# A change to a kernel

A Trainium2 kernel in raw Bass. Each change is traced through the code before it is run; then its result is given, and at the end why.

## The inputs

From the reference program:

~~~python
D_MODEL = 1024
BATCH = 1
SEQ = 512
DEPTH = 1
HEAD_DIM = 64
FOX_HEADS = 8
SB_HEADS = 4
POOL_GROUPS = 4
POOL_WINDOWS = (2, 4, 8, 16)
POOL_GROUP_DIM = 64
FOX_W = FOX_HEADS * HEAD_DIM
SB_W = SB_HEADS * HEAD_DIM
POOL_W = POOL_GROUPS * POOL_GROUP_DIM
D_MIX = FOX_W + POOL_W + SB_W
Q_BLOCK = 128
EPS = 1e-6
NEG = -1e30
IN_SPLITS = (
    FOX_W, FOX_W, FOX_W, FOX_W,
    FOX_HEADS,
    POOL_W, POOL_W,
    SB_W, SB_W, SB_W, SB_W,
)
D_IN = sum(IN_SPLITS)
DEPTH_2 = 2
N_A_LAYERS = DEPTH_2 // 2
N_B_LAYERS = DEPTH_2 - N_A_LAYERS
M_HEADS = 4
M_DV = D_MODEL // M_HEADS
M_DK = M_DV // 2
M_CHUNK = 64
GATE_CAP = 15.0
M_QK_W = M_HEADS * M_DK
M_V_W = M_HEADS * M_DV
M_IN_COLS = 2 * M_QK_W + 2 * M_V_W + 2 * M_HEADS
M_SPLITS = [M_QK_W, 2 * M_QK_W, 2 * M_QK_W + M_V_W, 2 * M_QK_W + 2 * M_V_W, 2 * M_QK_W + 2 * M_V_W + M_HEADS]
A_HEAD_DIM = 64
A_Q_HEADS = D_MODEL // A_HEAD_DIM
A_KV_HEADS = 4
A_GROUP = A_Q_HEADS // A_KV_HEADS
WINDOW = 128
PLE_DIM = 256
def setup_inputs(seed=0):
    out = dict(first_inputs(seed))
    for name, value in second_inputs(seed + 1).items():
        if name != "x":
            out[name + "_2"] = value
    return out
def setup_inputs(seed=0):
    import zlib
    import numpy as np
    out = dict(_drawn_inputs(seed))
    spreads = {}
    factors = {'norm_g': 4.388,
     'q_norm_g': 31.036,
     'k_norm_g': 26.308,
     'pool_scale': 22.882,
     'a_b_igate_2': 200.0,
     'a_head_norm_g_2': 200.0,
     'kv_b_2': 8.0,
     'b_b_q_2': 47.857,
     'b_sinks_2': 8.0,
     'b_b_o_2': 4.247,
     'ple_b_gate_2': 8.0,
     'a_b_fgate_2': 8.0}
    for name, (base, spread) in spreads.items():
        noise = np.random.default_rng([zlib.crc32(name.encode()), seed]).standard_normal(out[name].shape)
        drawn = base * np.exp(spread * noise) if base else spread * noise
        out[name] = __import__('jax').numpy.asarray(drawn.astype(out[name].dtype))
    for name, factor in factors.items():
        out[name] = (out[name] * factor).astype(out[name].dtype)
    return out
~~~

## The kernel

This version passes the check below. Parts that the changes do not touch are left out, as marked.

~~~python
from contextlib import ExitStack
import numpy as np
import concourse.bass as bass
from concourse import mybir
F32 = mybir.dt.float32
F32R = mybir.dt.float32r
I32 = mybir.dt.int32
BF16 = mybir.dt.bfloat16
ACT = mybir.ActivationFunctionType
ALU = mybir.AluOpType
P = 128
T = 512
NT = T // P
D = 1024
KD = D // P
D_FF = 4 * D
HALF_FF = D_FF // 2 // P
HD = 64
FOX_HEADS, SB_HEADS, POOL_GROUPS = 8, 4, 4
M_HEADS, M_DK, M_DV = 4, 128, 256
Q_HEADS = 16
POOL_WINDOWS = (2, 4, 8, 16)
PAD = POOL_WINDOWS[-1]
ROPE_DIM, ROPE_THETA = 16, 500000.0
# ... lines 25 to 31 left out
ACC = 4
PACKED_AT = {0: 0, 1: T, 3: T + 3 * P, 2: 2 * T}
# ... lines 34 to 44 left out
    def __init__(self, first, tiles, per_tile, act_before, dve_before, reader):
        self.first, self.tiles, self.per_tile, self.reader = first, tiles, per_tile, reader
        self.blocks = int(tiles * per_tile)
        self.last = first + self.blocks
        self.act_before, self.dve_before = act_before, dve_before
        self.before = act_before if reader == "act" else dve_before
# ... lines 51 to 62 left out
    half = ROPE_DIM // 2
# ... lines 64 to 90 left out
    at, cols = {}, []
    for name, a in parts.items():
        a = np.asarray(a, np.float32)
        at[name] = (sum(x.shape[1] for x in cols), a.shape[1])
        cols.append(a)
    return at, np.ascontiguousarray(np.concatenate(cols, 1))
CONST_AT, CONSTANTS = constant_columns()
# ... lines 98 to 102 left out
PARAM_AT = {}
for _name, _width in PARAM_WIDTHS:
    PARAM_AT[_name] = (sum(w for _, w in PARAM_AT.values()), _width)
N_PARAMS = sum(w for _, w in PARAM_WIDTHS)
Q_ORDER = [(2 * g + half) * 4 + j for g in range(2) for j in range(4) for half in range(2)]
# ... lines 108 to 121 left out
def early(i, n):
    return isinstance(i, int) and i < n
def build(nc, x, weights, constants, params, positions, ple_in, out):
    with ExitStack() as ctx:
        def sb(name, shape, dt=F32, where=ctx):
            return where.enter_context(nc.sbuf_tensor(name, shape, dt))
        def sem(name):
            return ctx.enter_context(nc.semaphore(name))
        X = sb("X", [P, KD, T])
# ... lines 131 to 135 left out
        CONST = sb("CONST", [P, CONSTANTS.shape[1]])
        PARAM = sb("PARAM", [P, N_PARAMS])
        SUM, SQSUM = sb("SUM", [P, T]), sb("SQSUM", [P, T])
        SQ = sb("SQ", [P, 2, T])
        MEAN, RSTD = sb("MEAN", [P, T]), sb("RSTD", [P, T])
# ... lines 141 to 152 stand in the diff
            PX = sb("PX", [P, 2, PAD + T], F32, part)
            V1 = sb("V1", [P, NT, 6, P], F32, part)
            with ExitStack() as sub:
                POS_I = sb("POS_I", [1, T], I32, sub)
                POS_F = sb("POS_F", [1, T], F32, sub)
                ANG, TURN = sb("ANG", [P, T], F32, sub), sb("TURN", [P, T], F32, sub)
# ... lines 159 to 172 stand in the diff
                ATT = sb("ATT", [P, 2, PACKED], F32, sub)
                SP_T = sb("SP_T", [P, 2, PACKED], F32, sub)
        with ExitStack() as part:
            MQK = sb("MQK", [P, 8, T], F32, part)
# ... lines 177 to 179 left out
            DEC = sb("DEC", [P, M_HEADS, PACKED], F32, part)
            STATS = sb("STATS", [P, M_HEADS, NT, 6], F32, part)
            AGGR = sb("AGGR", [P, M_HEADS, NT, 2], F32, part)
            with ExitStack() as sub:
                MG = sb("MG", [36, 3, T], F32, sub)
                ROWS = sb("ROWS", [M_HEADS, 4, T], F32, sub)
        with ExitStack() as part:
# ... lines 187 to 193 stand in the diff
            H_hi = sb("H_hi", [P, HALF_FF, T], F32R, part)
            H_lo = sb("H_lo", [P, HALF_FF, T], F32R, part)
            RELU = sb("RELU", [P, 2, T], F32, part)
            with ExitStack() as sub:
                SQR = sb("SQR", [P, 2, T], F32, sub)
# ... lines 199 to 202 left out
        PS = ctx.enter_context(nc.psum_tensor("PS", [P, 8, T], F32))
        def const(name, width=None, row=slice(None), skip=0):
            at, full = CONST_AT[name]
            return CONST[row, at + skip:at + skip + (width or full)]
        def param(name, i=0, rows=slice(None)):
            at = PARAM_AT[name][0]
# ... lines 209 to 224 left out
        centred, normed, x_ready = sem("centred"), sem("normed"), sem("x_ready")
        act_own, dve_own = sem("act_own"), sem("dve_own")
# ... lines 227 to 233 stand in the diff
        proj_part = sem("proj_part")
        pos_float, pos_wide = sem("pos_float"), sem("pos_wide")
        angle_ready, angle_done = sem("angle_ready"), sem("angle_done")
        qk_sq, qk_ms, qk_sd, qk_normed = sem("qk_sq"), sem("qk_ms"), sem("qk_sd"), sem("qk_normed")
        fox_soft, fox_rows, fox_gates_in = sem("fox_soft"), sem("fox_rows"), sem("fox_gates_in")
        pooled, pool_done = sem("pooled"), sem("pool_done")
        sb_scored, sb_soft, sb_sp1, sb_sp, sb_summed, sb_att, sb_weighed = (
            sem("sb_" + n) for n in ("scored", "soft", "sp1", "sp", "summed", "att", "weighed"))
        m_tanh, m_capped, m_soft, m_log_f, m_shifted, m_rows, m_cols_turned, m_cols = (
            sem("m_" + n) for n in ("tanh", "capped", "soft", "log_f", "shifted", "rows", "cols_turned", "cols"))
        m_spread, m_dec, m_scored, m_w, m_weighed, m_den_read, m_var, m_sd, m_normed, m_turned = (
            sem("m_" + n) for n in ("spread", "dec", "scored", "w", "weighed", "den_read", "var", "sd", "normed", "turned"))
# ... lines 246 to 253 stand in the diff
                self.sink_in = sem(name + "_sink_in")
# ... lines 255 to 274 stand in the diff
            return flat[:, 0:PACKED] if j is None else flat[:, PACKED_AT[j] + skip:PACKED_AT[j] + T - j * P]
        def packed(buffer, slot, j=None, skip=0, width=None):
            if j is None:
                return buffer[:, slot, :]
            at = PACKED_AT[j] + skip
# ... lines 280 to 284 left out
        TURNED_BANK = [0, 1, 2, 4, 5, 3, 6, 7]
        def mixed1(k):
            return QK[:, k, :] if not isinstance(k, int) or k < 4 else G1[:, k, :]
        H2F = MQK[:].rearrange("p a t -> p (a t)").rearrange("p (h i c) -> p h i c", h=M_HEADS, i=NT)
        class Own:
            def __init__(self, eng, s):
                self.eng, self.s, self.n = eng, s, 0
                self.loop, self.start, self.per = None, 0, 0
# ... lines 293 to 295 left out
            def wait(self):
                n = self.n
                if self.loop is not None:
                    n = self.start + (self.n - self.start) + self.loop * self.per
                self.eng.wait_ge(self.s, n)
            def enter(self, loop, per):
                self.loop, self.start, self.per = loop, self.n, per
            def leave(self, rounds):
                assert self.n - self.start == self.per, (self.n - self.start, self.per)
                self.n = self.start + rounds * self.per
                self.loop = None
        A_STAGE = {n: i for i, n in enumerate(["norm", "mixed1", "x1", "mixed2", "ln0", "ln1", "ple0", "mixed3",
                                               "ln2", "ln3"])}
# ... lines 309 to 348 left out
        def _(pe):
# ... lines 350 to 401 left out
            def turn_values(phase, at):
                ph = PLAN[phase]
                def turn(i):
# ... lines 405 to 407 left out
                    for t in range(NT):
                        mm = pe.transpose(PS[:, beside_bank(i), t * P:t * P + P], SQ[:, i % 2, t * P:t * P + P],
# ... lines 410 to 415 left out
            def norm_columns(source, at):
                for t in range(NT):
                    mm = pe.matmul(PS[:, 5, at + t:at + t + 1], source[:, t * P:t * P + P], const("mean", 1), start=True,
# ... lines 419 to 428 left out
            def head_norm(i):
# ... lines 430 to 432 left out
                if i >= 2:
# ... lines 434 to 503 stand in the diff
                    at = PARAM_AT["w_pool"][0] + c * P
                    pe.matmul(PS[:, 6 + c, :], PARAM[:, at:at + P], POOLED[:, c, :], start=True,
                              stop=True).then_inc(pool_done, 1)
            def stick_scores(h):
                if h == 1:
                    pe.wait_ge(mix_ready, KD + FOX_HEADS // 2)
                elif h >= 2:
                    pe.wait_ge(sb_att, h - 1)
                for j in range(NT):
                    mm = pe.matmul(packed_scores(h, j), SBK[:, h // 2, j * P:j * P + P], SBQ[:, h, j * P:T],
                                   start=j != 3, stop=True, skip_group_check=True)
                mm.then_inc(sb_scored, 1)
            def stick_breaking():
                def sums(h, tiles=range(NT)):
                    pe.wait_ge(sb_sp, NT * (h + 1))
                    for j in tiles:
# ... lines 520 to 524 left out
                        mm = pe.matmul(packed_scores(h, j)[:, 0:P], IDENT_B[:], BEFORE_B[:], start=False, stop=True,
# ... lines 526 to 528 left out
                def gate(i):
                    ph = PLAN["late1"]
                    slot = (ph.first + i) % W_SLOTS
                    pe.wait_ge(w_lo, ph.first + i + 1)
                    if i:
                        pe.wait_ge(by_act, ph.before + i)
                    for k in range(KD):
                        w = slice(k * P, k * P + P)
                        pe.matmul(PS[:, 7, :], W_hi[:, slot, w], A_hi[:, k, :], start=k == 0, stop=False)
                        pe.matmul(PS[:, 7, :], W_lo[:, slot, w], A_hi[:, k, :], start=False, stop=False)
                        done = pe.matmul(PS[:, 7, :], W_hi[:, slot, w], A_lo[:, k, :], start=False, stop=k == KD - 1)
                    done.then_inc(block_done, 1)
                def weigh(h):
                    c, half = h // 2, slice(h % 2 * HD, h % 2 * HD + HD)
                    pe.wait_ge(sb_att, h + 1)
                    for j in range(NT):
# ... lines 545 to 551 stand in the diff
                weigh(0)
                stick_scores(2)
                sums(1, range(1, NT))
                gate(0)
# ... lines 556 to 564 left out
            def memory_columns():
                pe.wait_ge(v_ready, 14)
                pe.wait_ge(m_rows, 1)
                for t in range(NT):
                    for r in range(2):
                        mm = pe.transpose(PS[:, 6, (t * 2 + r) * M_HEADS:(t * 2 + r + 1) * M_HEADS],
# ... lines 571 to 586 left out
                def scores(h):
                    if h:
                        pe.wait_ge(m_w, h)
                    for j in range(NT):
                        mm = pe.matmul(packed_scores(1, j), MQK[:, 2 * h + 1, j * P:j * P + P], MQK[:, 2 * h, j * P:T],
                                       start=j != 3, stop=True, skip_group_check=True)
                    mm.then_inc(m_scored, 1)
# ... lines 594 to 634 left out
            def project(l, i):
# ... lines 636 to 643 left out
                for k in range(2):
# ... lines 645 to 648 left out
                    mm = pe.matmul(PS[:, i % ACC, :], W_hi[:, slot, w], P_lo[:, k, :], start=False, stop=k == 1)
# ... lines 650 to 669 left out
            from_a("sbpool1", "norm")
# ... lines 671 to 687 stand in the diff
            from_a("qk2", "x1")
# ... lines 689 to 695 left out
            pe.wait_ge(mix_ready, 2 * KD + WOVEN)
# ... lines 697 to 702 left out
            def turn_behind_rope(i):
                pe.wait_ge(roped, 10)
# ... lines 705 to 720 stand in the diff
            embed(1)
        @block.scalar
        def _(act):
            own = Own(act, act_own)
            held, tables = [0], [8]
            def sums(phase, step):
                ph = PLAN[phase]
                def tile(i, j):
                    act.wait_ge(block_done, (i + 1) * int(ph.per_tile) + ph.first)
# ... lines 730 to 734 left out
            def hold():
                at = held[0] = held[0] % 8 + 1
                act.activation(HOLD_ACT[:, at:at + 1], HOLD_ACT[:, 0:1], ACT.Copy)
            def load_table(func):
                at = tables[0] = tables[0] + 1
# ... lines 740 to 789 left out
            def values(at_v, bias=False):
                def step(i, bank, at):
                    if i >= 2:
                        act.wait_ge(turned, at_v + i - 1)
                    if bias:
                        act.activation(SQ[:, i % 2, :], bank, ACT.Identity, bias=param("b_v", i)).then_inc(by_act, 1)
                    else:
                        act.activation(SQ[:, i % 2, :], bank, ACT.Copy).then_inc(by_act, 1)
                return step
            def into(dst, func, bias=None):
                def step(i, bank, at):
# ... lines 801 to 851 stand in the diff
                    own(act.activation(z, z, ACT.Exp, scale=-1.0))
                    own.wait()
                    act.activation(z, z, ACT.Ln, bias=1.0).then_inc(sb_soft, 1)
# ... lines 855 to 960 left out
            def embed(l):
# ... lines 962 to 971 left out
                for i in range(KD):
                    if l == 0:
                        split(X[:, i, :], i, "ple0", embedded, i + 1)
                    else:
                        act.wait_ge(embedded, KD + i + 1)
                        act.dma_start(out[i], X[:, i, :]).then_inc(out_done, 16)
            def rope(i, bank, at):
                if i >= 2:
                    act.wait_ge(roped, i - 1)
                act.activation(RAWQ[:, i % 2, :], bank, ACT.Identity, bias=param("b_rope", i)).then_inc(by_act, 1)
            first_norm()
            sums("qk1", fox_qk)
# ... lines 984 to 1008 stand in the diff
                split(X[:, k, :], k, 2, by_dve, PLAN["out1"].before + k + 1)
            sums("gates2", memory_gates)
            sums("qk2", into(lambda i: MQK[:, 2 * i if i < M_HEADS else 2 * (i - M_HEADS) + 1, :], ACT.Copy))
            sums("v2", values(6))
# ... lines 1013 to 1018 left out
            mlp(0)
# ... lines 1020 to 1037 stand in the diff
            embed(1)
            act.wait_ge(out_done, 16 * KD)
        @block.vector
        def _(dve):
            own = Own(dve, dve_own)
            def low_part(k, stage_at, source):
                dve.wait_ge(a_hi, k + (stage_at + 1))
                dve.tensor_tensor(A_lo[:, k, :], source, A_hi[:, k, :].bitcast(F32), ALU.subtract).then_inc(a_lo, 1)
            def prepare():
                dve.memset(MEAN[:], 1.0)
# ... lines 1048 to 1053 stand in the diff
                dve.wait_ge(zeroed, 1)
            def angles():
# ... lines 1056 to 1092 left out
                    dve.tensor_scalar(RSTD[:, t * P:t * P + P], const("ident"), SMALL[:, 48 + t:49 + t], None,
                                      ALU.mult).then_inc(diag_ready, 1)
# ... lines 1095 to 1127 left out
            def fox_qk():
                for i in range(8):
                    dve.wait_ge(qk_sd, i + 1)
                    own(dve.reciprocal(MIX[:, i % 2, :], MIX[:, i % 2, :]))
                    own.wait()
                    g = GK[:, 0:1] if i < 4 else param("k_norm_g")
                    dve.scalar_tensor_tensor(out=QK[:, i, :], in0=QK[:, i, :], scalar=g, in1=MIX[:, i % 2, :],
                                             op0=ALU.mult, op1=ALU.mult).then_inc(qk_normed, 1)
            def store_values(at_v, n, dst):
# ... lines 1137 to 1195 stand in the diff
                own(dve.memset(WIN[:, :, 0:PAD], 0.0))
                for c in range(2):
                    src, dst = PX[:, c, :], 0
                    steps = POOL_WINDOWS[2 * c + 1].bit_length() - 1
                    for s in range(steps):
                        rows = slice(HD, P) if s == steps - 1 else slice(0, P)
                        own.wait()
# ... lines 1203 to 1233 left out
                def mix(c):
                    dve.wait_ge(sb_weighed, 2 * c + 2)
                    dve.wait_ge(late_gates, 1)
                    dve.tensor_tensor(mixed1(6 + c), PS[:, 6 + c, :], G1[:, 6 + c, :], ALU.mult).then_inc(mix_ready, 1)
# ... lines 1238 to 1386 left out
                def mix(f):
                    dve.wait_ge(m_turned, f + 1)
                    mix_slot(f, 24)
                    dve.scalar_tensor_tensor(out=MIX[:, f % 2, :], in0=PS[:, TURNED_BANK[f], :], scalar=param("head_g", f),
                                             in1=O2[:, f, :], op0=ALU.mult, op1=ALU.mult).then_inc(mix_ready, 1)
# ... lines 1392 to 1407 left out
            def rope():
                ph = PLAN["rope3"]
                for i in range(10):
# ... lines 1411 to 1419 left out
                    dve.tensor_tensor(QK3[:, i, :], QK3[:, i, :], ROT[:], ALU.add).then_inc(roped, 1)
# ... lines 1421 to 1425 left out
            dve.tensor_copy(IDENT_B[:], const("ident"))
            dve.tensor_copy(FOX_MASK_B[:], const("fox_mask"))
# ... lines 1428 to 1434 stand in the diff
            pool()
# ... lines 1436 to 1452 stand in the diff
                low_part(k, KD * A_STAGE["x1"], X[:, k, :])
# ... lines 1454 to 1457 left out
            layer_norm(0, KD * A_STAGE["ln0"])
            mlp(0)
# ... lines 1460 to 1477 stand in the diff
            layer_norm(3, KD * A_STAGE["ln3"])
            embed(1)
def _blocks(w):
    k, m = w.shape
# ... lines 1482 to 1501 left out
        half = D_FF // 2
# ... lines 1503 to 1512 left out
    def col(v, at=0):
# ... lines 1514 to 1522 left out
    sinks = np.broadcast_to(a["b_sinks_2"][0][np.array(Q_ORDER)][None, :], (P, Q_HEADS))
# ... lines 1524 to 1559 left out
~~~

## The check

Each version is built for the chip and then run in the instruction-level simulator with its race detector on. The run must end, and the outputs must be finite and agree with the reference within bounds. A version can fail by a data race, a semaphore race, a deadlock, NaN or inf, wrong values, a read of memory that it has not written, or a refusal by the build. The simulator fills memory that was never written with NaN and refuses most reads of bytes that still belong to an earlier tile.

## Change 1, to the kernel above

~~~diff
--- before.py
+++ after.py
@@ -141,12 +141,13 @@
         COS, SIN = sb("COS", [P, T]), sb("SIN", [P, T])
         MIX = sb("MIX", [P, 2, T])
         SMALL = sb("SMALL", [P, 64])
+        NEG_SINK = sb("NEG_SINK", [P, Q_HEADS])
         GK = sb("GK", [P, 1])
         EPS_COL = sb("EPS_COL", [P, 2])
         HOLD, HOLD_ACT = sb("HOLD", [1, 1 + W_SLOTS]), sb("HOLD_ACT", [1, 20])
         IDENT_B, FOX_MASK_B = sb("IDENT_B", [P, P], BF16), sb("FOX_MASK_B", [P, P], BF16)
         BEFORE_B, PAST_B = sb("BEFORE_B", [P, P], BF16), sb("PAST_B", [P, P], BF16)
-        BAND_MASK_B, ONE_B = sb("BAND_MASK_B", [P, 2 * P], BF16), sb("ONE_B", [3, P], BF16)
+        BAND_MASK_B, ONE_B = sb("BAND_MASK_B", [P, 2 * P], BF16), sb("ONE_B", [P, P], BF16)
         with ExitStack() as part:
             QK = sb("QK", [P, 8, T], F32, part)
             SBQ, SBK = sb("SBQ", [P, SB_HEADS, T], F32, part), sb("SBK", [P, 2, T], F32, part)
@@ -159,14 +160,13 @@
                 ROT_TMP = sb("ROT_TMP", [P, T], F32, sub)
             G1 = sb("G1", [P, 8, T], F32, part)
             with ExitStack() as sub:
-                NEG_C = sb("NEG_C", [3, FOX_HEADS, T], BF16, sub)
+                NEG_C = sb("NEG_C", [P, FOX_HEADS, T], BF16, sub)
                 with ExitStack() as prelude:
                     FF = sb("FF", [FOX_HEADS, 3, T], F32, prelude)
                     FF_PART = sb("FF_PART", [FOX_HEADS, 3, T], BF16, prelude)
                 with ExitStack() as prelude:
                     WIN = sb("WIN", [P, 2, PAD + T], F32, prelude)
                     POOLED = sb("POOLED", [P, 2, T], F32, prelude)
-                STAGE_Q = sb("STAGE_Q", [P, 2, T], F32, sub)
                 PR, PT = sb("PR", [P, 2, T], F32, sub), sb("PT", [P, 2, T], F32, sub)
                 O_T = sb("O_T", [P, NT, P], F32, sub)
             with ExitStack() as sub:
@@ -187,7 +187,6 @@
             QK3 = sb("QK3", [P, 10, T], F32, part)
             V3 = sb("V3", [P, NT, 2, P], F32, part)
             RAWQ, ROT = sb("RAWQ", [P, 2, T], F32, part), sb("ROT", [P, T], F32, part)
-            STAGE_Q3 = sb("STAGE_Q3", [P, 2, T], F32, part)
             PR3, PT3 = sb("PR3", [P, 2, T], F32, part), sb("PT3", [P, 2, T], F32, part)
             O_T3 = sb("O_T3", [P, NT, P], F32, part)
         with ExitStack() as part:
@@ -227,7 +226,7 @@
         turned = sem("turned")
         v_ready = sem("v_ready")
         zeroed, hold_set = sem("zeroed"), sem("hold_set")
-        stage_zeroed = sem("stage_zeroed")
+        rows_zeroed = sem("rows_zeroed")
         mix_ready = sem("mix_ready")
         gated = sem("gated")
         embedded = sem("embedded")
@@ -246,8 +245,8 @@
         late_gates = sem("late_gates")
         rope_swapped, roped = sem("rope_swapped"), sem("roped")
         class Attention:
-            def __init__(self, name):
-                self.staged = sem(name + "_staged")
+            def __init__(self, name, pairs, paired, keys):
+                self.pairs, self.paired, self.keys = pairs, paired, keys
                 self.scored = sem(name + "_scored")
                 self.scores_read = sem(name + "_scores_read")
                 self.maxed = sem(name + "_maxed")
@@ -255,20 +254,34 @@
                 self.sinked = sem(name + "_sinked")
                 self.exped = sem(name + "_exped")
                 self.turned = sem(name + "_turned")
-                self.turned_read = sem(name + "_turned_read")
+                self.read_by_act = sem(name + "_read_by_act")
+                self.read_by_dve = sem(name + "_read_by_dve")
                 self.weighed = sem(name + "_weighed")
                 self.o_read = sem(name + "_o_read")
                 self.pair_turned = sem(name + "_pair_turned")
-        FOX, SWA = Attention("fox"), Attention("swa")
+                self.steps = NT * pairs
+                self.per_step = 1 if paired else 2
+                self.per_pair = NT * self.per_step
+            def groups(self, v):
+                return [(v, (0, 1))] if self.paired else [(2 * v, (0,)), (2 * v + 1, (1,))]
+            def width(self, v):
+                return self.keys(v % NT)[1]
+            def at(self, v, h):
+                return h * self.width(v) if self.paired else 0
         def fox_keys(i):
             return 0, (i + 1) * P
         def swa_keys(i):
             return (0, P) if i == 0 else ((i - 1) * P, 2 * P)
-        def sink_at(p, h):
-            at = PARAM_AT["sinks"][0]
-            if isinstance(p, int):
-                return slice(at + 2 * p + h, at + 2 * p + h + 1)
-            return bass.ds(p * 2 + (at + h), 1)
+        FOX, SWA = Attention("fox", 4, False, fox_keys), Attention("swa", 8, True, swa_keys)
+        def score_bank(v, h):
+            return 2 + 2 * (v % 2) + h
+        def sum_columns(p):
+            return SMALL[:, 16 + 8 * (p % 2):24 + 8 * (p % 2)]
+        def sink_pair(p, neg=False):
+            if neg:
+                return NEG_SINK[:, 2 * p:2 * p + 2]
+            at = PARAM_AT["sinks"][0] + 2 * p
+            return PARAM[:, at:at + 2]
         def packed_scores(h, j=None, skip=0):
             banks = PS[:, 3:6, :] if h % 2 == 0 else PS[:, 0:3, :]
             flat = banks.rearrange("p b t -> p (b t)")
@@ -434,70 +447,72 @@
                     pe.wait_ge(qk_sd, i - 1)
                 pe.matmul(PS[:, beside_bank(i), :], const("head_mean"), SQ[:, i % 2, :], start=True,
                           stop=True).then_inc(qk_ms, 1)
-            def softmax_attention(S, keys, stage, values, mask, log_gates=None):
-                PR_, PT_, O_, Q_ = stage
+            def softmax_attention(S, stage, queries, keys_of, values, mask, mixed_before, log_gates=None, last=None):
+                PR_, PT_, O_ = stage
                 def turn_outputs(p):
-                    pe.wait_ge(S.o_read, p * 2 + 2)
+                    pe.wait_ge(S.o_read, p + 1)
                     for t in range(NT):
-                        mm = pe.transpose(PS[:, 2, t * P:t * P + P], O_[:, t, :], const("ident"))
+                        mm = pe.transpose(PS[:, p % 2, t * P:t * P + P], O_[:, t, :], const("ident"))
                     mm.then_inc(S.pair_turned, 1)
-                def pair(p, k_tile, next_k=None, first=False, last=None):
-                    def u(n):
-                        return p * 8 + n
-                    def scores(pair_, n, k_tile):
-                        h, i = n // NT, n % NT
-                        first, width = keys(i)
-                        bank = 3 + n % 3
-                        if i == 0:
-                            pe.wait_ge(S.staged, pair_ * 2 + (h + 1))
-                        if n >= 3:
-                            pe.wait_ge(S.exped, u(n) - 2)
-                        pe.matmul(PS[:, bank, 0:width], Q_[:, h, i * P:i * P + P], k_tile[:, first:first + width],
-                                  start=True, stop=False)
+                def scores(v):
+                    p, i = v // NT, v % NT
+                    first, width = S.keys(i)
+                    if v >= 2:
+                        pe.wait_ge(S.exped, 2 * (v - 1))
+                    for h in range(2):
+                        half = slice(h * HD, h * HD + HD)
+                        pe.matmul(PS[:, score_bank(v, h), 0:width], queries(p)[half, i * P:i * P + P],
+                                  keys_of(p)[half, first:first + width], start=True, stop=False)
+                    mw = min(mask.shape[1], width)
+                    for h in range(2):
+                        bank = score_bank(v, h)
                         if log_gates is not None:
-                            pe.matmul(PS[:, bank, 0:width], ONE_B[:], log_gates(pair_, h)[:, 0:width], start=False,
-                                      stop=False)
-                        mw = mask.shape[1] if width >= mask.shape[1] else width
+                            pe.matmul(PS[:, bank, 0:width], ONE_B[:], log_gates(p, h)[:, 0:width], start=False, stop=False)
                         mm = pe.matmul(PS[:, bank, width - mw:width], IDENT_B[:], mask[:, mask.shape[1] - mw:], start=False,
                                        stop=True)
-                        mm.then_inc(S.scored, 1)
-                    def transposes(n):
-                        first, width = keys(n % NT)
-                        pe.wait_ge(S.exped, u(n) + 1)
-                        if not early(u(n), 2):
-                            pe.wait_ge(S.turned_read, u(n) - 1)
+                    mm.then_inc(S.scored, 1)
+                def read(n):
+                    by = S.read_by_dve if n % 2 else S.read_by_act
+                    pe.wait_ge(by, n // 2 + 1)
+                def transposes(v, n, heads):
+                    pe.wait_ge(S.exped, 2 * v + heads[-1] + 1)
+                    if n >= 2:
+                        read(n - 2)
+                    for h in heads:
+                        for j in range(S.width(v) // P):
+                            at = S.at(v, h) + j * P
+                            mm = pe.transpose(PS[:, 6 + n % 2, at:at + P], PR_[:, n % 2, at:at + P], const("ident"))
+                    mm.then_inc(S.turned, 1)
+                def weigh(v, n, heads):
+                    p, i = v // NT, v % NT
+                    keys_from, width = S.keys(i)
+                    read(n)
+                    if n % S.per_pair == 0 and p >= 2:
+                        pe.wait_ge(mix_ready, mixed_before + p - 1)
+                    for h in heads:
+                        half = slice(h * HD, h * HD + HD)
                         for j in range(width // P):
-                            mm = pe.transpose(PS[:, 6 + n % 2, j * P:j * P + P], PR_[:, n % 2, j * P:j * P + P],
-                                              const("ident"))
-                        mm.then_inc(S.turned, 1)
-                    def weigh(n):
-                        h, i = n // NT, n % NT
-                        keys_from, width = keys(i)
-                        pe.wait_ge(S.turned_read, u(n) + 1)
-                        if i == 0 and not first:
-                            pe.wait_ge(S.o_read, p * 2 + (h - 1))
-                        for j in range(width // P):
-                            mm = pe.matmul(PS[:, h, i * P:i * P + P], PT_[:, n % 2, j * P:j * P + P],
-                                           values(p, keys_from // P + j), start=j == 0, stop=(j + 1) * P == width)
-                        mm.then_inc(S.weighed, 1)
-                    if first:
-                        scores(p, 0, k_tile)
-                        scores(p, 1, k_tile)
-                    for n in range(8):
-                        if n + 2 < 8:
-                            scores(p, n + 2, k_tile)
-                        transposes(n)
-                        if n:
-                            weigh(n - 1)
-                        if n == 3 and not first:
-                            turn_outputs(p - 1)
-                        if n + 2 >= 8 and next_k is not None:
-                            scores(p + 1, n - 6, next_k)
-                    if last:
-                        last()
-                    weigh(7)
-                pair.turn_outputs = turn_outputs
-                return pair
+                            at = S.at(v, h) + j * P
+                            mm = pe.matmul(PS[:, p % 2, i * P + h * HD:i * P + h * HD + HD], PT_[:, n % 2, at:at + P],
+                                           values(p, keys_from // P + j)[:, half], start=j == 0, stop=(j + 1) * P == width)
+                    mm.then_inc(S.weighed, 1)
+                before = None
+                scores(0)
+                scores(1)
+                for v in range(S.steps):
+                    for n, heads in S.groups(v):
+                        transposes(v, n, heads)
+                        if before:
+                            weigh(*before)
+                        before = v, n, heads
+                    if v + 2 < S.steps:
+                        scores(v + 2)
+                    if v % NT == 2 and v > NT:
+                        turn_outputs(v // NT - 1)
+                if last:
+                    last()
+                weigh(*before)
+                turn_outputs(S.pairs - 1)
             def pool_product():
                 for c in range(2):
                     pe.wait_ge(pooled, c + 1)
@@ -545,7 +560,6 @@
                         mm = pe.matmul(PS[half, 6 + c, j * P:T], V1[:, j, 4 + c, half], packed(ATT, h % 2, j),
                                        start=j == 0, stop=j == NT - 1, skip_group_check=True)
                     mm.then_inc(sb_weighed, 1)
-                pair.turn_outputs(3)
                 stick_scores(1)
                 sums(0)
                 sums(1, range(0, 1))
@@ -671,17 +685,13 @@
             from_a("v1", "norm", turn_values("v1", 0))
             pool_product()
             from_a("silu1", "norm")
-            pair = softmax_attention(FOX, fox_keys, (PR, PT, O_T, STAGE_Q),
-                                     lambda p, j: V1[:, j, p, :], FOX_MASK_B,
-                                     lambda p, h: NEG_C[:, p * 2 + h, :])
             pe.wait_ge(fox_gates_in, 48)
             pe.wait_ge(v_ready, 6)
+            pe.wait_ge(qk_normed, 8)
             pe.wait_ge(by_act, PLAN["late1"].before)
-            k = lambda p: QK[:, p + 4, :]
-            pair(0, k(0), k(1), first=True)
-            with pe.Fori(1, 3) as p:
-                pair(p, k(p), k(p + 1))
-            pair(3, k(3), last=lambda: stick_scores(0))
+            softmax_attention(FOX, (PR, PT, O_T), lambda p: QK[:, p, :], lambda p: QK[:, p + 4, :],
+                              lambda p, j: V1[:, j, p, :], FOX_MASK_B, KD, lambda p, h: NEG_C[:, p * 2 + h, :],
+                              last=lambda: stick_scores(0))
             stick_breaking()
             from_a("out1", "mixed1")
             from_a("gates2", "x1")
@@ -705,16 +715,8 @@
                 turn_v3(i)
             from_a("v3", "ple0", turn_behind_rope)
             pe.wait_ge(v_ready, 16)
-            for g in range(2):
-                pair = softmax_attention(SWA, swa_keys, (PR3, PT3, O_T3, STAGE_Q3),
-                                         lambda p, j: V3[:, j, g, :], BAND_MASK_B)
-                k = QK3[:, g, :]
-                if g == 0:
-                    pair(0, k, k, first=True)
-                with pe.Fori(4 * g + (g == 0), 4 * g + 3) as p:
-                    pair(p, k, k)
-                pair(4 * g + 3, k, QK3[:, 1, :] if g == 0 else None)
-            pair.turn_outputs(7)
+            softmax_attention(SWA, (PR3, PT3, O_T3), lambda p: QK3[:, p + 2, :], lambda p: QK3[:, p // 4, :],
+                              lambda p, j: V3[:, j, p // 4, :], BAND_MASK_B, KD * A_STAGE["mixed3"])
             from_a("out3", "mixed3")
             layer_stats(2)
             mlp(1)
@@ -801,51 +803,47 @@
                     b = {} if bias is None else {"bias": param(bias, i)}
                     act.activation(dst(i), bank, func, **b).then_inc(by_act, 1)
                 return step
-            def softmax_attention(S, keys, stage, mixed_at=None, sinks=False):
-                PR_, PT_, Q_ = stage
-                def place(p, h, query, first=False):
-                    if not first:
-                        act.wait_ge(S.scored, p * 8 + (4 * h - 4))
-                        hold()
-                    half = slice(h * HD, h * HD + HD)
-                    act.activation(Q_[half, h, :], query[half], ACT.Copy).then_inc(S.staged, 1)
+            def softmax_attention(S, stage, mixed_at=None):
+                PR_, PT_ = stage
                 def mixed(p):
                     act.wait_ge(mix_ready, p + (mixed_at + 1))
-                    hold()
                     act.activation(A_hi[:, p, :], MIX[:, 0, :], ACT.Copy).then_inc(a_hi, 1)
-                def pair(p, queries, first=False, last=False):
-                    def u(n):
-                        return p * 8 + n
-                    def copy(n):
-                        _, width = keys(n % NT)
-                        act.wait_ge(S.turned, u(n) + 1)
-                        if not early(u(n), 2):
-                            act.wait_ge(S.weighed, u(n) - 1)
-                        act.activation(PT_[:, n % 2, 0:width], PS[:, 6 + n % 2, 0:width], ACT.Copy).then_inc(S.turned_read, 1)
-                    def sink(h):
-                        act.wait_ge(S.sink_in, p * 2 + (h + 1))
-                        e = SMALL[:, 8 + 4 * h:12 + 4 * h]
-                        act.activation(e, e, ACT.Exp).then_inc(S.sinked, 1)
-                    for n in range(8):
-                        _, width = keys(n % NT)
-                        act.wait_ge(S.maxed, u(n) + 1)
-                        act.activation(PR_[:, n % 2, 0:width], PS[:, 3 + n % 3, 0:width], ACT.Exp, bias=SMALL[:, n:n + 1],
-                                       accum_out=SMALL[:, 16 + n:17 + n]).then_inc(S.exped, 1)
-                        if n:
-                            copy(n - 1)
-                        if n == 4 and sinks:
-                            sink(0)
-                        if n == 5 and not first and mixed_at is not None:
+                def exponent(v, n, h):
+                    p, i, width, at = v // NT, v % NT, S.width(v), S.at(v, h)
+                    act.wait_ge(S.maxed, v + 1)
+                    if n >= 2:
+                        act.wait_ge(S.turned, n - 1)
+                    act.activation(PR_[:, n % 2, at:at + width], PS[:, score_bank(v, h), 0:width], ACT.Exp,
+                                   bias=SMALL[:, 2 * i + h:2 * i + h + 1],
+                                   accum_out=sum_columns(p)[:, 2 * i + h:2 * i + h + 1]).then_inc(S.exped, 1)
+                def copy(v, n, heads):
+                    width = len(heads) * S.width(v)
+                    act.wait_ge(S.turned, n + 1)
+                    if n >= 2:
+                        act.wait_ge(S.weighed, n - 1)
+                    act.activation(PT_[:, n % 2, 0:width], PS[:, 6 + n % 2, 0:width], ACT.Copy).then_inc(S.read_by_act, 1)
+                before = None
+                for v in range(S.steps):
+                    p, i = v // NT, v % NT
+                    for n, heads in S.groups(v):
+                        for h in heads:
+                            exponent(v, n, h)
+                            if before and before[1] % 2 == 0:
+                                copy(*before)
+                            before = None
+                        before = v, n, heads
+                    if mixed_at is not None:
+                        if i == 0 and p:
+                            act.wait_ge(S.sink_in, p)
+                            act.activation(SMALL[:, 8:16], SMALL[:, 8:16], ACT.Exp).then_inc(S.sinked, 1)
+                        if i == 3 and p:
                             mixed(p - 1)
-                        if n == 1 and not first:
-                            place(p, 1, queries(p))
-                        if n == 3 and not last:
-                            place(p + 1, 0, queries(p + 1))
-                    copy(7)
-                    if sinks:
-                        sink(1)
-                pair.place, pair.mixed = place, mixed
-                return pair
+                if before[1] % 2 == 0:
+                    copy(*before)
+                if mixed_at is not None:
+                    act.wait_ge(S.sink_in, S.pairs)
+                    act.activation(SMALL[:, 8:16], SMALL[:, 8:16], ACT.Exp).then_inc(S.sinked, 1)
+                    mixed(S.pairs - 1)
             def stick_breaking():
                 def softplus(h):
                     z = packed(ATT, h % 2)
@@ -984,25 +982,17 @@
             head_sd(7)
             sums("gates1", fox_gates)
             act.wait_ge(fox_rows, 3)
+            act.wait_ge(rows_zeroed, 1)
             for part in range(3):
                 act.dma_start(NEG_C[part:part + 1, :, :], FF_PART[:, part, :]).then_inc(fox_gates_in, 16)
             sums("sbpool1", sb_pool)
             sums("v1", values(0))
             angles()
             sums("silu1", into(lambda i: G1[:, i, :], ACT.Silu))
-            pair = softmax_attention(FOX, fox_keys, (PR, PT, STAGE_Q))
-            act.wait_ge(qk_normed, 8)
             act.wait_ge(fox_gates_in, 48)
             act.wait_ge(pool_done, 2)
-            act.wait_ge(stage_zeroed, 1)
-            queries = lambda p: QK[:, p, :]
-            for h in range(2):
-                pair.place(0, h, queries(0), first=True)
             load_table(ACT.Exp)
-            pair(0, queries, first=True)
-            with act.Fori(1, 3) as p:
-                pair(p, queries)
-            pair(3, queries, last=True)
+            softmax_attention(FOX, (PR, PT))
             stick_breaking()
             act.wait_ge(block_done, PLAN["out1"].last)
             for k in range(KD):
@@ -1020,18 +1010,9 @@
             embed(0)
             sums("rope3", rope)
             act.wait_ge(roped, 10)
-            pair = softmax_attention(SWA, swa_keys, (PR3, PT3, STAGE_Q3), 24, True)
-            act.wait_ge(stage_zeroed, 2)
-            queries = lambda p: QK3[:, p + 2, :]
-            for h in range(2):
-                pair.place(0, h, queries(0), first=True)
             load_table(ACT.Exp)
             sums("v3", values(14, True))
-            pair(0, queries, first=True)
-            with act.Fori(1, 7) as p:
-                pair(p, queries)
-            pair(7, queries, last=True)
-            pair.mixed(7)
+            softmax_attention(SWA, (PR3, PT3), KD * A_STAGE["mixed3"])
             squares("out3", 2)
             layer_norm(2, "mix_g1", "mix_b1", "ln2")
             mlp(1)
@@ -1048,6 +1029,7 @@
                 dve.memset(SQSUM[:], 0.0)
                 dve.memset(PX[:, :, 0:PAD], 0.0)
                 dve.memset(SBQ[:], 0.0)
+                dve.memset(NEG_C[:], 0.0).then_inc(rows_zeroed, 1)
                 dve.memset(HOLD_ACT[:], 0.0)
                 dve.memset(EPS_COL[:, 1:2], LN_EPS)
                 dve.memset(EPS_COL[:, 0:1], EPS).then_inc(zeroed, 1)
@@ -1137,59 +1119,74 @@
                 for i in range(n):
                     dve.wait_ge(turned, at_v + i + 1)
                     dve.tensor_copy(dst(i), PS[:, 4 + i % 2, :].rearrange("p (t f) -> p t f", t=NT)).then_inc(v_ready, 1)
-            def softmax_attention(S, keys, O_, a_at, sinks, gate):
-                def outputs(p, h):
-                    total, e = SMALL[:, 16 + 4 * h:20 + 4 * h], SMALL[:, 8 + 4 * h:12 + 4 * h]
-                    dve.wait_ge(S.weighed, p * 8 + (4 * h + 4))
-                    if sinks:
-                        dve.wait_ge(S.sinked, p * 2 + (h + 1))
-                        own(dve.tensor_tensor(total, total, e, ALU.add))
+            def softmax_attention(S, PT_, O_, a_at=None, gate=None):
+                def maxima(v):
+                    p, i, width = v // NT, v % NT, S.width(v)
+                    raw, neg = SMALL[:, 32 + 2 * (v % 2):34 + 2 * (v % 2)], SMALL[:, 2 * i:2 * i + 2]
+                    bank = score_bank(v, 0)
+                    dve.wait_ge(S.scored, v + 1)
+                    dve.tensor_reduce(raw, PS[:, bank:bank + 2, 0:width], mybir.AxisListType.X,
+                                      ALU.max).then_inc(S.scores_read, 1)
+                    dve.wait_ge(S.scores_read, v + 1)
+                    if gate:
+                        dve.tensor_scalar(neg, raw, -1.0, None, ALU.mult).then_inc(S.maxed, 1)
+                    else:
+                        dve.scalar_tensor_tensor(out=neg, in0=raw, scalar=-1.0, in1=sink_pair(p, True), op0=ALU.mult,
+                                                 op1=ALU.min).then_inc(S.maxed, 1)
+                def copy(v, n, heads):
+                    width = len(heads) * S.width(v)
+                    dve.wait_ge(S.turned, n + 1)
+                    if n >= 2:
+                        dve.wait_ge(S.weighed, n - 1)
+                    dve.tensor_copy(PT_[:, n % 2, 0:width], PS[:, 6 + n % 2, 0:width]).then_inc(S.read_by_dve, 1)
+                def sinks(p):
+                    dve.wait_ge(S.maxed, NT * (p + 1))
+                    dve.tensor_tensor(SMALL[:, 8:16].rearrange("p (i h) -> p i h", h=2),
+                                      SMALL[:, 0:8].rearrange("p (i h) -> p i h", h=2),
+                                      sink_pair(p).unsqueeze(1).broadcast_to([P, NT, 2]), ALU.add).then_inc(S.sink_in, 1)
+                def outputs(p):
+                    total = sum_columns(p)
+                    dve.wait_ge(S.weighed, S.per_pair * (p + 1))
+                    if not gate:
+                        dve.wait_ge(S.sinked, p + 1)
+                        own(dve.tensor_tensor(total, total, SMALL[:, 8:16], ALU.add))
                         own.wait()
                     own(dve.reciprocal(total, total))
                     own.wait()
-                    half = slice(h * HD, h * HD + HD)
-                    dve.tensor_tensor(O_[:, :, half], PS[:, h, :].rearrange("p (i c) -> p i c", i=NT)[:, :, half],
-                                      total.unsqueeze(2).broadcast_to([P, NT, HD]), ALU.mult).then_inc(S.o_read, 1)
-                def pair(p, first_pair=False):
-                    def u(n):
-                        return p * 8 + n
-                    for n in range(8):
-                        _, width = keys(n % NT)
-                        h = n // NT
-                        raw, neg_max = SMALL[:, 32 + n % 2:33 + n % 2], SMALL[:, n:n + 1]
-                        dve.wait_ge(S.scored, u(n) + 1)
-                        dve.tensor_reduce(raw, PS[:, 3 + n % 3, 0:width], mybir.AxisListType.X,
-                                          ALU.max).then_inc(S.scores_read, 1)
-                        dve.wait_ge(S.scores_read, u(n) + 1)
-                        if sinks:
-                            dve.tensor_scalar(neg_max, raw, sinks(p, h), -1.0, ALU.max, ALU.mult).then_inc(S.maxed, 1)
-                        else:
-                            dve.tensor_scalar(neg_max, raw, -1.0, None, ALU.mult).then_inc(S.maxed, 1)
-                        if sinks and n % NT == NT - 1:
-                            dve.wait_ge(S.maxed, u(n) + 1)
-                            dve.tensor_scalar(SMALL[:, 8 + 4 * h:12 + 4 * h], SMALL[:, 4 * h:4 * h + 4], sinks(p, h), None,
-                                              ALU.add).then_inc(S.sink_in, 1)
-                        if n == 2 and not first_pair:
-                            outputs(p - 1, 1)
-                        if n == 4 and not first_pair:
-                            mix(p - 1)
-                        if n == 5:
-                            outputs(p, 0)
-                        if n == 7 and not first_pair and not gate:
-                            low_part(p - 1, a_at, MIX[:, 0, :])
+                    dve.tensor_tensor(O_[:].rearrange("p t (h c) -> p (t h) c", h=2),
+                                      PS[:, p % 2, :].rearrange("p (n c) -> p n c", c=HD),
+                                      total.unsqueeze(2).broadcast_to([P, 2 * NT, HD]), ALU.mult).then_inc(S.o_read, 1)
                 def mix(p):
                     if not gate:
                         dve.wait_ge(a_lo, p + a_at)
                     dve.wait_ge(S.pair_turned, p + 1)
                     if gate:
-                        dve.tensor_tensor(mixed1(p), PS[:, 2, :], gate(p), ALU.mult).then_inc(mix_ready, 1)
+                        dve.tensor_tensor(mixed1(p), PS[:, p % 2, :], gate(p), ALU.mult).then_inc(mix_ready, 1)
                     else:
-                        dve.tensor_copy(MIX[:, 0, :], PS[:, 2, :]).then_inc(mix_ready, 1)
-                def mixed(p):
-                    mix(p)
-                    low_part(p, a_at, MIX[:, 0, :])
-                pair.outputs, pair.mix, pair.mixed = outputs, mix, mixed
-                return pair
+                        dve.tensor_copy(MIX[:, 0, :], PS[:, p % 2, :]).then_inc(mix_ready, 1)
+                before = None
+                for v in range(S.steps):
+                    p, i = v // NT, v % NT
+                    maxima(v)
+                    if i == NT - 1 and not gate:
+                        sinks(p)
+                    if before:
+                        copy(*before)
+                    before = next(((v, n, heads) for n, heads in S.groups(v) if n % 2), None)
+                    if i == 1 and p:
+                        outputs(p - 1)
+                    if i == 3 and p:
+                        mix(p - 1)
+                    if i == 0 and p >= 2 and not gate:
+                        low_part(p - 2, a_at, MIX[:, 0, :])
+                if before:
+                    copy(*before)
+                if not gate:
+                    low_part(S.pairs - 2, a_at, MIX[:, 0, :])
+                outputs(S.pairs - 1)
+                mix(S.pairs - 1)
+                if not gate:
+                    low_part(S.pairs - 1, a_at, MIX[:, 0, :])
             def pool():
                 dve.wait_ge(fox_gates_in, 48)
                 dve.wait_ge(by_act, PLAN["v1"].act_before)
@@ -1428,7 +1425,8 @@
             dve.tensor_copy(BEFORE_B[:], const("before_add"))
             dve.tensor_copy(PAST_B[:], const("past_add"))
             dve.tensor_copy(BAND_MASK_B[:], const("band_mask"))
-            dve.tensor_copy(ONE_B[:], const("one", P, slice(0, 3)))
+            dve.tensor_copy(ONE_B[:], const("one"))
+            dve.tensor_scalar(NEG_SINK[:], PARAM[:, PARAM_AT["sinks"][0]:PARAM_AT["sinks"][0] + Q_HEADS], -1.0, None, ALU.mult)
             fox_qk()
             fox_gates()
             angles()
@@ -1436,17 +1434,8 @@
             store_values(0, 6, lambda i: V1[:, :, i, :])
             pool_outputs()
             own.wait()
-            dve.memset(STAGE_Q[:], 0.0).then_inc(stage_zeroed, 1)
-            pair = softmax_attention(FOX, fox_keys, O_T, 8, None, lambda p: G1[:, p, :])
             dve.wait_ge(by_act, PLAN["late1"].before)
-            pair(0, True)
-            with dve.Fori(1, 4) as p:
-                own.enter(p - 1, 2)
-                pair(p)
-                own.leave(3)
-            pair.outputs(3, 1)
-            own.wait()
-            pair.mix(3)
+            softmax_attention(FOX, PT, O_T, gate=lambda p: G1[:, p, :])
             stick_breaking()
             residual("out1")
             for k in range(KD):
@@ -1460,18 +1449,9 @@
             layer_norm(1, KD * A_STAGE["ln1"])
             embed(0)
             dve.wait_ge(angle_done, 2)
-            dve.memset(STAGE_Q3[:], 0.0).then_inc(stage_zeroed, 1)
             rope()
             store_values(14, 2, lambda i: V3[:, :, i, :])
-            pair = softmax_attention(SWA, swa_keys, O_T3, KD * A_STAGE["mixed3"], lambda p, h: PARAM[:, sink_at(p, h)],
-                                     None)
-            pair(0, True)
-            with dve.Fori(1, 8) as p:
-                own.enter(p - 1, 4)
-                pair(p)
-                own.leave(7)
-            pair.outputs(7, 1)
-            pair.mixed(7)
+            softmax_attention(SWA, PT3, O_T3, KD * A_STAGE["mixed3"])
             residual("out3", 2, ALPHA, "b_o")
             layer_norm(2, KD * A_STAGE["ln2"])
             mlp(1)
~~~

### Trace

1. Hunks in order.
- Buffers: `NEG_SINK` [P,16] added; `ONE_B` and `NEG_C` grow from 3 to 128 partitions; `STAGE_Q` and `STAGE_Q3` are removed, which moves `PR`, `PT`, `O_T` and their SWA twins.
- Semaphores: `stage_zeroed` becomes `rows_zeroed`; `staged` goes; `turned_read` splits into `read_by_act` and `read_by_dve`.
- `Attention` takes pairs, paired and keys; new helpers `score_bank` (banks 2 to 5), `sum_columns` (SMALL 16 to 31) and `sink_pair`.
- PE attention: unrolled, K=64 scores, outputs in bank `p % 2`, copies from banks 6 and 7, waits on `mix_ready`.
- Stick-breaking loses `turn_outputs(3)`; the call sites change.
- ACT attention: exponents, even copies, sinks, `mixed`; the call passes `KD * A_STAGE["mixed3"]` where it passed 24.
- DVE: memset of `NEG_C`, maxima over two banks, odd copies, outputs, mix; constants and calls.

2. `NEG_C`: are its extra rows written? `dve.memset(NEG_C[:], 0.0).then_inc(rows_zeroed, 1)` comes before ACT's `act.wait_ge(rows_zeroed, 1)` and the three row DMAs. PE waits `fox_gates_in` 48. `G1` takes 16 KiB, more than the 10 KiB of POS_I, POS_F, ANG, TURN and ROT_TMP, so the early memset does not fall on those. The product with ones then sums three real rows and 125 zero rows, provided `const("one")` is P wide and all ones; its definition is left out.

3. Moved buffers: after `NEG_C` (8 KiB), PR is at 8 to 12 KiB, PT at 12 to 16, O_T at 16 to 18. WIN occupies 8192 to 12416 bytes and POOLED ends at 16512. ACT writes PR after `pool_done` 2, which follows `pooled` 2 and the DVE's WIN work; PT and O_T writes follow PE's `turned` or `weighed`, issued after `pool_product`. SP_T slot 1 (15 to 20 KiB) now covers O_T, but `turn_outputs(S.pairs - 1)` on PE precedes `stick_scores(1)`, on which head 1 depends. Closed.

4. FOX scores: 16 steps, two turns n per step. v=0 uses banks 2,3; v=1 banks 4,5; v=2 banks 2,3 after `exped` 2. Do two row tiles meet in one bank? h=0 (partitions 0 to 63) writes bank 2 and h=1 (64 to 127) bank 3; the K=128 matmuls follow on the same queue in another tiling mode than the K=64 ones, and the Trainium skill's PSUM page has the collision between different row tiles of one tiling mode. Both operands share the partition half, so K=64 is legal.

5. FOX copies: n=0 and n=2 go to ACT, n=1 and n=3 to DVE. `transposes` at n=2 waits `read_by_act` 1, which is n=0's copy. PR slot reuse waits `turned` n-1, PT slot reuse waits `weighed` n-1. Width at i=3 is 512, one bank. At v=15 n is 30 and 31; `transposes(15, 31, (1,))` waits `exped` 32, so `stick_scores(0)` into banks 3 to 5 follows all score reads. Closed.

6. FOX outputs: weigh fills bank 0 for p=0 over n=0..7; `outputs(0)` at DVE v=5 waits `weighed` 8; PE `turn_outputs(0)` at v=6 waits `o_read` 1; `mix(0)` at v=7 waits `pair_turned` 1. PE reuses bank 0 at p=2 only after `mix_ready` `KD + 1`. Is 8 the count before FOX? `stick_scores(1)` waits `KD + FOX_HEADS // 2` = 12 and formerly guarded bank 2 against `mix(3)`, which is consistent with a start of 8. Each group inside a bank finishes before the next `start`, so the cleared bits lose no sum. No cycle appears.

7. SMALL columns: negatives 0 to 7, sinks 8 to 15, sums 16 to 31, raw 32 to 35; disjoint. A negative pair for step v+4 is rewritten only after `scored` v+5, and `scores(v+4)` waits `exped` 2(v+3), so step v's exponent is done. NEG_SINK is written by DVE long before SWA; the wait for PARAM is in left-out lines.

8. SWA, the changed constant. Which semaphore does 24 belong to? The old ACT call passed 24, and `mixed` did `act.wait_ge(mix_ready, p + (mixed_at + 1))`: p=0 waited 25, p=7 waited 32. The new call passes `KD * A_STAGE["mixed3"]`. The list is norm 0, mixed1 1, x1 2, mixed2 3, ln0 4, ln1 5, ple0 6, mixed3 7, so this is 56. The new wait is the same line: p=0 now waits `mix_ready` 57. PE has the same 56 as `mixed_before`; at p=2 it waits `mix_ready` 57.

9. Could `mix_ready` already stand at 56 when SWA starts? In the passing code the last `pair.mixed(7)` on ACT read `MIX[:, 0, :]`, with only `mix_ready` 32 to order it after DVE's last `tensor_copy(MIX[:, 0, :], ...)`. A count at or above 32 before that copy would have let ACT read early, and a count below 32 after it would have hung. SWA adds eight, so the start is exactly 24. The number 56 fits `a_hi` and `a_lo`, which DVE uses as `a_at` both before and after; it is a count of operand blocks, not of `mix_ready`.

10. Following SWA by hand. DVE v=7: `mix(0)` waits `a_lo` 56, `pair_turned` 1, and raises `mix_ready` to 25. ACT v=7 (p=1, i=3): `mixed(0)` waits `mix_ready` 57 and stops. DVE v=8: `maxima(8)` can pass if the scores came, then `copy` of n=7, then `low_part(0, 56, ...)` waits `a_hi` 57, which only ACT's `mixed(0)` can give. DVE therefore stops at v=8, with `mix_ready` at 25. No later DVE increment is reachable, since the remaining mixes stand after this wait on the same queue.

11. PE side: `transposes(8, ...)` waits `exped` 17, whose exponent ACT issues only after `mixed(0)`; PE stops as well, and beyond that `weigh` for p=2 would wait `mix_ready` 57. Other engines add nothing: the printed increments of `mix_ready` in SWA are DVE's. The cycle is ACT on `mix_ready`, DVE on `a_hi`, PE on `exped`.

12. Remaining places: sinks add [P,4,2] with a broadcast pair, legal shapes; sink exponent for p-1 waits `sink_in` p, given at v=4p-1. `QK3` is read by PE after `roped` 10, `QK` after `qk_normed` 8. Space falls in the two attention parts, since two stage buffers go.

13. Weighing: FOX closes on its waits, and the layout moves close. The one certain fault is the base for `mix_ready` in SWA, 56 against a real 24, on ACT and PE alike. It does not depend on schedule. The forecast is that the run stops in the second attention, with no earlier race found.

Verdict before the run: it deadlocks (chance of passing: 4 in 100).

### Result

The version deadlocked.

~~~text
DeadlockException: Deadlock detected!
simulate(): machine quiescent with 11 timeline(s) still parked — deadlock:
  Core 0: ACT waits for DVE, DVE waits for ACT.
  The program has branches, so an instruction said to be still to come may never run.
  Core 0: ACT is stuck at I-8165 (Activation, kernel.py:810): mix_ready (Sem143) is 25 and must be >= 57. DVE I-10034 (TensorCopy, kernel.py:1166) would add 1, but comes 15 instructions after I-10007, where DVE is stuck; 6 more instructions would add to it.
  Core 0: DVE is stuck at I-10007 (TensorTensor, kernel.py:1026): a_hi (Sem117) is 56 and must be >= 57. ACT I-8165 (Activation, kernel.py:810) would add 1, but ACT is stuck at it; 23 more instructions would add to it.
  Core 0: PE is stuck at I-4975 (EventSemaphore, just before kernel.py:484): swa_exped (Sem205) is 16 and must be >= 18. ACT I-8168 (Activation, kernel.py:816) would add 1, but comes 2 instructions after I-8165, where ACT is stuck; 47 more instructions would add to it.
  Core 0: PL is stuck at I-12
~~~

## Trying a fix

Steps 8 to 11 found this: ACT's `mixed(0)` needs `mix_ready` 57 at 25, DVE's `low_part(0)` needs `a_hi` 57 at 56, and PE needs `swa_exped` 18 at 16. Base 56 counts operand blocks; `mix_ready` starts at 24. The ACT and PE calls both need 24.

~~~diff
--- before.py
+++ after.py
@@ -717,5 +717,5 @@
             pe.wait_ge(v_ready, 16)
             softmax_attention(SWA, (PR3, PT3, O_T3), lambda p: QK3[:, p + 2, :], lambda p: QK3[:, p // 4, :],
-                              lambda p, j: V3[:, j, p // 4, :], BAND_MASK_B, KD * A_STAGE["mixed3"])
+                              lambda p, j: V3[:, j, p // 4, :], BAND_MASK_B, 24)
             from_a("out3", "mixed3")
             layer_stats(2)
@@ -1013,5 +1013,5 @@
             load_table(ACT.Exp)
             sums("v3", values(14, True))
-            softmax_attention(SWA, (PR3, PT3), KD * A_STAGE["mixed3"])
+            softmax_attention(SWA, (PR3, PT3), 24)
             squares("out3", 2)
             layer_norm(2, "mix_g1", "mix_b1", "ln2")
~~~

ACT now waits 25 after DVE's `mix(0)`, raises `a_hi` to 57 and frees `low_part(0)`. PE at p=2 waits 25 before it reuses bank 0. DVE keeps 56 for `a_hi` and `a_lo`. No buffer or increment changes. The last pair closes too: `mix(6)` frees ACT's `mixed(6)` before `low_part(6)`. The risk left is a race or wrong values in the rest of SWA, which no run has reached; the indices and halves agree with the old ones. Chance of passing: 88 in 100.

The patched version passed the check.

The pass confirms both base changes together; the patched version was not run on a chip. The patch cures the fault: ACT and PE wait for counts that DVE reaches, with no order beyond what ACT's read of `MIX` and PE's reuse of the output banks need. It gives up nothing of the change. DVE rightly keeps 56 for `a_lo` and `a_hi`. Neither hunk was run alone, so the need for the PE one rests on counting. The 18 for `swa_exped` that the try credits to steps 8 to 11 comes from the message; step 11 gave 17.

## Why change 1 failed

A wait must be reachable by increments that do not themselves depend on it. The rule comes from the code: DVE's next `mix` stands behind `low_part`, and that needs ACT's `mixed`. Before the change the ACT call passed the literal 24, the count of `mix_ready` itself, and PE had no wait on it in SWA. A chip would hang as well; the Trainium skill's hang-debugging page lists unsatisfiable semaphore waits as a cause.

The trace in hindsight. The forecast was right, by the real cause. Step 8 found 56 in place of 24, step 9 derived the start of 24 from the old last wait, and step 10 gave the two stops that the message prints.

Step 11 is false in "waits `exped` 17": the wait is `2 * v + heads[-1] + 1` = 16 + 1 + 1 = 18, since both heads share one turn. Its "The cycle is ACT on `mix_ready`, DVE on `a_hi`, PE on `exped`" is also false: the cycle is ACT and DVE, and PE only waits behind it.

The contents of `const("one")` in step 2 and the peak of space, which step 12 did not count, rested on left-out lines. The pass of the patched version bears out the first, and its build shows that the space suffices.

To carry over. When a rewrite replaces a literal semaphore base with a named expression, recompute its value and check it against that semaphore's own count at that point; a base that is right for `a_hi` and `a_lo` can be far beyond what `mix_ready` ever reaches.
